# A change to a kernel

A Trainium2 kernel in Tile. Each change is traced through the code before it is run; then its result is given, and at the end why.

## The inputs

From the reference program:

~~~python
D_MODEL = 1024
BATCH = 1
SEQ = 256
DEPTH = 1
HEAD_DIM = 64
N_HEADS_FOX = 8
N_HEADS_MOBA = 8
FOX_WIDTH = N_HEADS_FOX * HEAD_DIM
MOBA_WIDTH = N_HEADS_MOBA * HEAD_DIM
MIX_WIDTH = FOX_WIDTH + MOBA_WIDTH
IN_WIDTH = 3 * FOX_WIDTH + 3 * MOBA_WIDTH + N_HEADS_FOX
Q_BLOCK = 128
MOBA_BLOCK = 256
MOBA_TOPK = 3
MOBA_Q_CHUNK = 64
NUM_BUCKETS = 32
MAX_DISTANCE = 128
N_EXPERTS = 32
TOP_K = 4
D_EXPERT = D_MODEL
SWIGLU_LIMIT = 7.0
SWIGLU_ALPHA = 1.702
EXPERT_ROW_BLOCK = 128
RMS_EPS = 1e-6
D_FF = 2816
F_GROUPS = 4
F_GROUP_CH = 128
F_WIDTH = F_GROUPS * F_GROUP_CH
DA_HEADS = 4
DA_HEAD_DIM = 64
DA_V_DIM = 2 * DA_HEAD_DIM
QK_WIDTH = DA_HEADS * 2 * DA_HEAD_DIM
V_WIDTH = DA_HEADS * DA_V_DIM
GATE_WIDTH = 2 * D_MODEL
IN_WIDTH_2 = F_WIDTH + 2 * QK_WIDTH + V_WIDTH + GATE_WIDTH
REL_BUCKETS = 32
REL_MAX_DIST = 128
NORM_EPS = 1e-6
SUBLN_EPS = 1e-5
_drawn_inputs = setup_inputs
def setup_inputs(seed=0):
    out = dict(first_inputs(seed))
    for name, value in second_inputs(seed + 1).items():
        if name != "x":
            out[name + "_2"] = value
    return out
def setup_inputs(seed=0):
    import zlib
    import numpy as np
    out = dict(_drawn_inputs(seed))
    spreads = {}
    factors = {'g_post_ffn': 3.39,
     'b_router': 2.841,
     'b_gate_up': 8.0,
     'b_down': 8.0,
     'ffn1_norm_2': 6.884,
     'mix_norm_2': 4.402,
     'lambda_q2_2': 37.52,
     'lambda_k2_2': 200.0,
     'subln_g_2': 179.325,
     'ffn2_norm_2': 29.562,
     'final_norm_2': 22.516,
     'rel_bias_2': 7.101,
     'lambda_k1_2': 4.118}
    for name, (base, spread) in spreads.items():
        noise = np.random.default_rng([zlib.crc32(name.encode()), seed]).standard_normal(out[name].shape)
        drawn = base * np.exp(spread * noise) if base else spread * noise
        out[name] = jnp.asarray(drawn.astype(out[name].dtype))
    for name, factor in factors.items():
        out[name] = (out[name] * factor).astype(out[name].dtype)
    return out
~~~

## The kernel

This version passes the check below. Parts that the changes do not touch are left out, as marked.

~~~python
import numpy as np
from contextlib import ExitStack
import concourse.bass as bass
import concourse.tile as tile
from concourse import mybir
import concourse._compat as _compat
def _quiet(msg, *args, **kwargs):
    pass
_compat.warn_once_per_call_stack = _quiet
_compat.log.warn_once_per_call_stack = _quiet
try:
    bass.log.warn_once_per_call_stack = _quiet
except Exception:
    pass
F32 = mybir.dt.float32
F32R = mybir.dt.float32r
BF = mybir.dt.bfloat16
I32 = mybir.dt.int32
U8 = mybir.dt.uint8
AF = mybir.ActivationFunctionType
OP = mybir.AluOpType
ET = mybir.EngineType
PSUM = bass.MemoryType.PSUM
AX = mybir.AxisListType
T, D, KD = 256, 1024, 8
NE, SL = 32, 64
FF, NFF = 2816, 22
RING = 6
NEG = -1.0e30
BIG = 1.0e6
_V = {}
# ... lines 32 to 38 left out
NVEC = _n
def _consts():
    p = np.arange(128)
    ident = np.eye(128)
    ones = np.ones((128, 128))
    iota = np.tile(np.arange(64), 2)[None, :] + np.zeros((128, 1))
# ... lines 45 to 74 left out
BID_THR = [1, 2, 3, 4, 5, 6, 7, 8, 12, 16, 23, 32, 46, 64, 91]
OVERFLOW_IFS = True
def build(tc, A, out, dbg=None):
# ... lines 78 to 81 left out
    keep = ctx.enter_context(tc.tile_pool(name="keep", bufs=1))
    rings = []
    def open_ring(n):
        cm = tc.tile_pool(name=f"ring{len(rings)}", bufs=n, reuse_waits="tile")
        rings.append({"cm": cm, "pool": cm.__enter__(), "cap": n, "live": []})
    def close_ring():
        rings.pop()["cm"].__exit__(None, None, None)
    open_ring(4)
    open_ring(RING - 4)
    dram = ctx.enter_context(tc.tile_pool(name="scratch", bufs=1, space=bass.MemoryType.DRAM))
    def dump(name, t):
        if name in dbg:
            nc.sync.dma_start(dbg[name], t)
    xT = keep.tile([128, KD, T], F32, name="xT")
    vecs = keep.tile([128, NVEC], F32, name="vecs")
    c1 = keep.tile([128, 416], F32, name="c1")
    nc.sync.dma_start(vecs, A["vecs"])
    nc.sync.dma_start(c1, A["c1"])
    ident, ones, iota, sel3 = c1[:, 0:128], c1[:, 128:256], c1[:, 256:384], c1[:, 384:416]
    def V(name, j=None):
        a, b = _V[name]
        return vecs[:, a:b] if j is None else vecs[:, a + j:a + j + 1]
    plan = []
    def add(key, src, cols=4096, parts=128):
        plan.append((key, src, cols, parts))
# ... lines 107 to 125 left out
    def plan_ffn(n):
        for c in range(11):
            add((n, "gu", c), A[n + "_gu"][c])
            if c % 2 == 0:
                k0 = 2 * c
                nk = min(4, NFF - k0)
                add((n, "dn", c // 2), A[n + "_wd"][128 * k0:128 * (k0 + nk), :].rearrange("(k p) f -> p k f", p=128),
                    1024 * nk)
# ... lines 134 to 144 left out
    tiles = {}
    state = {"issued": 0, "done": set()}
    first2 = index["ffn1", "gu", 0]
    def fill():
        while state["issued"] < len(plan):
# ... lines 150 to 163 left out
            t = rg["pool"].tile([128, 4096], F32, name="ring")
# ... lines 165 to 170 left out
    def chunk(key):
        return tiles[index[key]]
    def release(key):
        i = index[key]
        tiles.pop(i)
        state["done"].add(i)
        fill()
    def split(pool, src, shape, tag, bufs, pattern=None):
        hi = pool.tile(shape, F32R, name=tag + "h", bufs=bufs)
        lo = pool.tile(shape, F32R, name=tag + "l", bufs=bufs)
        nc.scalar.activation(hi, src, AF.Copy)
        nc.vector.tensor_tensor(lo, src, hi.bitcast(F32), op=OP.subtract)
        return hi, lo
    class Stream:
        def __init__(self, pool, pieces, bufs):
            self.pool, self.pieces, self.bufs = pool, pieces, bufs
            self.made, self.used, self.t = 0, 0, {}
        def _make(self, n):
            while self.made < min(n, len(self.pieces)):
# ... lines 190 to 193 left out
                hi = self.pool.tile([128, 512], F32R, name="wh", bufs=self.bufs)
                lo = self.pool.tile([128, 512], F32R, name="wl", bufs=self.bufs)
# ... lines 196 to 206 left out
        def get(self):
            self._make(self.used + 1)
            self.used += 1
            return self.t.pop(self.used - 1)
        def ahead(self, n=None):
            self._make(self.used + (n or self.bufs - 1))
    def cols(key, kk=KD, tiles_=4):
        out_ = []
        for j in range(tiles_):
            for h in range(kk // 4):
                out_.append((key, lambda c, j=j, h=h: c.rearrange("p (k n) -> p k n", k=kk)[
                    :, 4 * h:4 * h + 4, 128 * j:128 * j + 128], j == tiles_ - 1 and h == kk // 4 - 1))
        return out_
    def krows(key, nk, n=512):
        m = n // 512
        return [(key, lambda c, i=i: c[:, 512 * i:512 * i + 512], i == nk * m - 1) for i in range(nk * m)]
    def mm3(o, wh, wl, mh, ml, start, stop):
        nc.tensor.matmul(o, lhsT=wh, rhs=mh, start=start, stop=False, skip_group_check=True)
        nc.tensor.matmul(o, lhsT=wh, rhs=ml, start=False, stop=False, skip_group_check=True)
        nc.tensor.matmul(o, lhsT=wl, rhs=mh, start=False, stop=stop, skip_group_check=True)
    def rstd_of(pool, ps_sum, n, eps, newton, tags=("rsv", "rsr")):
        v = pool.tile([128, T], F32, name=tags[0], bufs=1)
        nc.vector.tensor_scalar(v, ps_sum, 1.0 / n, eps, op0=OP.mult, op1=OP.add)
        r = pool.tile([128, T], F32, name=tags[1], bufs=1)
        nc.scalar.activation(r, v, AF.Ln)
        nc.scalar.activation(r, r, AF.Exp, scale=-0.5)
        if newton:
            a = pool.tile([128, T], F32, name="sq", bufs=3)
            nc.vector.scalar_tensor_tensor(a, r, -0.5, v, op0=OP.mult, op1=OP.mult)
            nc.vector.tensor_mul(a, a, r)
            nc.vector.scalar_tensor_tensor(r, a, 1.5, r, op0=OP.add, op1=OP.mult)
        return r
    LNEXP = "natural_log_exp_and_others"
    nc.scalar.preload_act_table_set(LNEXP)
    fa = ExitStack()
    pa = fa.enter_context(tc.tile_pool(name="pa", bufs=1, side="right"))
    ps = fa.enter_context(tc.tile_pool(name="psa", bufs=2, space=PSUM))
    c2 = pa.tile([128, 1036], F32, name="c2")
    mask, tri, strict = c2[:, 0:256], c2[:, 256:768], c2[:, 768:896]
    sel16, ab, flip = c2[:, 896:904], c2[:, 904:908], c2[:, 908:1036]
    oh = pa.tile([32, 384], F32, name="st", bufs=2)
    rb = pa.tile([32, 8], F32, name="rb")
    wr = keep.tile([128, KD, NE], F32, name="wr")
    wf = pa.tile([128, KD, 128], F32, name="vb")
    nc.gpsimd.memset(wf, 0.0)
    nc.sync.dma_start(xT, A["xT"])
    def small():
        for i in range(2):
            nc.sync.dma_start(wf[:, :, 8 * i:8 * i + 8], A["win_f"])
        nc.sync.dma_start(c2, A["c2"][:, 0:1036])
        nc.sync.dma_start(oh, A["c2"][0:32, 1036:1420])
        nc.sync.dma_start(rb, A["rel_bias"])
        nc.sync.dma_start(wr, A["w_router"].rearrange("(k p) e -> p k e", p=128))
    state["small"] = small
    fill()
    cs32 = pa.tile([128, KD, 32], F32, name="cs32")
    nc.vector.memset(cs32, 0.0)
    sg = pa.tile([128, KD], F32, name="sg")
# ... lines 265 to 268 left out
    def sumsq_tile(pool, pst, src, k, n=KD, eng="act"):
        sq = pool.tile([128, T], F32, name="sq", bufs=3)
        nc.scalar.activation(sq, src, AF.Square)
        nc.tensor.matmul(pst, lhsT=ones, rhs=sq, start=(k == 0), stop=(k == n - 1), skip_group_check=True)
    pss = ps.tile([128, T], F32, name="mm")
# ... lines 274 to 276 left out
    xr = pa.tile([128, KD, T], F32, name="qkb")
    for k in range(KD):
        nc.vector.tensor_mul(xr[:, k], xT[:, k], rs)
    mod = keep.tile([128, 48], F32, name="mod")
    ada_row = {}
    def ada(j):
        ada_a(j)
        ada_b(j)
    def ada_a(j):
        w = chunk(("ada", j))
        p = ps.tile([128, 512], F32, name="mm")
        for r in range(2):
            for g in range(4):
                k = 4 * r + g
                nc.tensor.matmul(p[32 * g:32 * g + 32], lhsT=cs32[:, k], rhs=w[:, 512 * k:512 * k + 512],
                                 start=(r == 0), stop=(r == 1), skip_group_check=True)
        release(("ada", j))
        ada_row[j] = pa.tile([128, 512], F32, name="row", bufs=1)
        nc.vector.tensor_copy(ada_row[j], p)
    def ada_b(j):
        row = ada_row.pop(j)
        pm = ps.tile([128, 4], F32, name="mm")
        for i in range(4):
            nc.tensor.matmul(pm[:, i:i + 1], lhsT=row[:, 128 * i:128 * i + 128], rhs=ones[:, 0:1],
                             start=True, stop=True)
        b0 = _V["b_ada"][0] + 4 * j
        nc.vector.tensor_add(mod[:, 4 * j:4 * j + 4], pm, vecs[:, b0:b0 + 4])
    for j in range(4):
        ada(j)
    def gain(name, sc0, g):
        a = keep.tile([128, KD], F32, name=name)
        nc.vector.scalar_tensor_tensor(a, mod[:, sc0:sc0 + 8], 1.0, V(g), op0=OP.add, op1=OP.mult)
        return a
    gm = gain("gm", 8, "g_pre_mix")
    biasM = keep.tile([128, 8, T], F32, name="bias8")
    def moba_table():
        pb = ps.tile([8, 384], F32, name="mm")
        nc.tensor.matmul(pb, lhsT=rb, rhs=oh, start=True, stop=True)
        tb = pa.tile([8, 384], F32, name="row", bufs=1)
        nc.vector.tensor_copy(tb, pb)
        tbd = dram.tile([8, 384], F32, name="tbd")
        nc.gpsimd.dma_start(tbd, tb)
        tap = tbd[:, :]
        nc.gpsimd.dma_start(biasM, bass.AP(tensor=tap.tensor, offset=tap.offset, ap=[[1, 128], [384, 8], [1, T]]))
    def moba_flip(i):
        p = ps.tile([128, 2, T], F32, name="mm")
        nc.tensor.matmul(p, lhsT=flip, rhs=biasM[:, 2 * i:2 * i + 2], start=True, stop=True)
        nc.vector.tensor_tensor(biasM[:, 2 * i:2 * i + 2], p, mask[:, None, :].to_broadcast([128, 2, T]), op=OP.add)
    qk, qT, kT, vt = {}, {}, {}, {}
    def proj_out(n):
        qk[n] = pa.tile([128, 2, 4, T], F32, name="qk" + n)
        qT[n], kT[n] = qk[n][:, 0], qk[n][:, 1]
        vt[n] = pa.tile([128, 2, 512], F32, name="v" + n)
# ... lines 330 to 334 left out
        pq_ = cols(("win", g))
# ... lines 336 to 339 left out
    ws = Stream(pa, pieces, 4)
    def proj_tile(st, p, bh, bl, kk=KD):
        for h in range(kk // 4):
            wh, wl = st.get()
            for i in range(4):
                k = 4 * h + i
                s = slice(128 * i, 128 * i + 128)
                mm3(p, wh[:, s], wl[:, s], bh[:, k], bl[:, k], k == 0, k == kk - 1)
            st.ahead()
    def proj_tok(st, pool, bh, bl):
        p = [pool.tile([128, 512], F32, name="mm") for _ in range(2)]
        for k in range(KD):
            wh, wl = st.get()
            for tt in range(2):
                s = slice(128 * tt, 128 * tt + 128)
                mm3(p[tt], bh[:, k, s], bl[:, k, s], wh, wl, k == 0, k == KD - 1)
            st.ahead()
        return p
    bg = keep.tile([96, 3072], BF, name="bg")
    def expert_bias():
        b = chunk(("bexp",))
        for i in range(12):
            s = slice(256 * i, 256 * i + 256)
            nc.gpsimd.tensor_copy(bg[0:96, s], b[0:96, s])
            r = pa.tile([96, 256], F32, name="cumS", bufs=2)
            for g in (32, 64):
                nc.gpsimd.tensor_tensor(r[g:g + 32], b[g:g + 32, s], bg[g:g + 32, s], op=OP.subtract)
                nc.gpsimd.tensor_copy(bg[g:g + 32, s], r[g:g + 32])
                if g == 64:
                    nc.gpsimd.tensor_tensor(r[g:g + 32], r[g:g + 32], bg[g:g + 32, s], op=OP.subtract)
                    nc.gpsimd.tensor_copy(bg[g:g + 32, s], r[g:g + 32])
    def q_tile(n, j):
        p = ps.tile([128, T], F32, name="mm")
        proj_tile(ws, p, hh, hl)
        nc.scalar.activation(qT[n][:, j], p, AF.Copy, scale=0.125)
    def k_tile(n, j):
        p = ps.tile([128, T], F32, name="mm")
        proj_tile(ws, p, hh, hl)
        nc.vector.tensor_copy(kT[n][:, j], p)
    hh = pa.tile([128, KD, T], F32R, name="big_h")
    hl = pa.tile([128, KD, T], F32R, name="big_l")
    for k in range(KD):
        nc.scalar.activation(hh[:, k], xr[:, k], AF.Identity, bias=mod[:, k:k + 1], scale=gm[:, k:k + 1])
        t = pa.tile([128, T], F32, name="sq", bufs=3)
# ... lines 384 to 393 left out
    pf = ps.tile([128, T], F32, name="mm")
    proj_tile(ws, pf, hh, hl)
    z = pa.tile([16, T], F32, name="z")
    az = pa.tile([16, T], F32, name="sq", bufs=3)
    lfT = pa.tile([128, 2, 16], F32, name="lfT")
    cum = {}
    cumB = pa.tile([16, T], F32, name="cumB")
# ... lines 401 to 406 left out
    def forget_sums():
        p = ps.tile([128, 2, 16], F32, name="sc", bufs=2)
        for tt in range(2):
            nc.tensor.transpose(p[:, tt], z[:, 128 * tt:128 * tt + 128], ident[0:16, 0:16])
        nc.vector.tensor_copy(lfT, p)
        pc = ps.tile([16, T], F32, name="sc", bufs=2)
        for tt in range(2):
            nc.tensor.matmul(pc, lhsT=lfT[:, tt], rhs=tri[:, T * tt:T * tt + T], start=(tt == 0), stop=(tt == 1))
        cum["A"] = pa.tile([16, T], F32, name="z")
        nc.vector.tensor_scalar(cum["A"], pc, ab[0:16, 0:1], ab[0:16, 1:2], op0=OP.mult, op1=OP.add)
        nc.vector.tensor_scalar(cumB, pc, ab[0:16, 2:3], ab[0:16, 3:4], op0=OP.mult, op1=OP.add)
    for tt, p in enumerate(proj_tok(ws, ps, hh, hl)):
# ... lines 419 to 421 left out
    PT = {}
    def head(h):
        return ("a", h) if h < 8 else ("b", h - 8)
    def scores(h):
# ... lines 426 to 428 left out
        p = ps.tile([128, 384], F32, name="sc", bufs=2)
        fox = n == "a"
        if fox:
            cs = pa.tile([16, T], F32, name="cumS", bufs=2)
# ... lines 433 to 440 left out
        s = pa.tile([128, 384], F32, name="s", bufs=2)
        nm = pa.tile([128, 2], F32, name="nm", bufs=2)
        sm = pa.tile([128, 2], F32, name="sm", bufs=4)
# ... lines 444 to 452 left out
    def trans(h):
        s, _ = PT[h]
        pt = ps.tile([128, 384], F32, name="pt", bufs=1)
        for i in range(3):
            nc.tensor.transpose(pt[:, 128 * i:128 * i + 128], s[:, 128 * i:128 * i + 128], ident)
        st_[h] = pa.tile([128, 384], F32, name="st", bufs=2)
        if h % 2:
            nc.scalar.activation(st_[h], pt, AF.Copy)
        else:
            nc.vector.tensor_copy(st_[h], pt)
    def pv(h):
        n, hd = head(h)
        _, sm = PT.pop(h)
        st = st_.pop(h)
        if h % 2 == 0:
            pmix[h // 2] = (ps.tile([128, 2, 128], F32, name="mix", bufs=1),
                            pa.tile([128, 2, 128], F32, name="mix", bufs=4))
# ... lines 470 to 479 left out
    def mixT(j):
        _, mx = pmix.pop(j)
        pt = ps.tile([128, T], F32, name="vv", bufs=2)
        for i in range(2):
            nc.tensor.transpose(pt[:, 128 * i:128 * i + 128], mx[:, i], ident)
        nc.scalar.activation(mh[:, j], pt, AF.Copy)
        nc.vector.tensor_tensor(ml[:, j], pt, mh[:, j].bitcast(F32), op=OP.subtract)
# ... lines 487 to 489 left out
    for h in range(17):
        if h < 16:
            scores(h)
        if h == 8:
            mh = pa.tile([128, KD, T], F32R, name="big_h")
            ml = pa.tile([128, KD, T], F32R, name="big_l")
            expert_bias()
        if h < 8:
# ... lines 498 to 500 left out
            if h == 0:
                pvb = [ps.tile([128, 512], F32, name="vv", bufs=2) for _ in range(2)]
# ... lines 503 to 527 left out
    gtm = keep.tile([128, KD], F32, name="gtm")
    nc.vector.tensor_mul(gtm, mod[:, 16:24], V("g_post_mix"))
    gf = gain("gf", 32, "g_pre_ffn")
    gtf = keep.tile([128, KD], F32, name="gtf")
    nc.vector.tensor_mul(gtf, mod[:, 40:48], V("g_post_ffn"))
    ys = pa.tile([128, KD, T], F32, name="qka")
    pss = ps.tile([128, T], F32, name="sc", bufs=2)
    late = []
    for nt in range(KD):
        p = ps.tile([128, T], F32, name="mm")
        proj_tile(ws, p, mh, ml)
        sq = pa.tile([128, T], F32, name="sq", bufs=3)
# ... lines 540 to 544 left out
    nc.tensor.matmul(pss, lhsT=ones, rhs=late.pop(0), start=False, stop=True, skip_group_check=True)
    rs = rstd_of(pa, pss, D, 1e-6, True)
    pss = ps.tile([128, T], F32, name="sc", bufs=2)
# ... lines 548 to 553 left out
    h2 = pa.tile([128, KD, T], F32, name="qkb")
    for k in range(KD):
        t = pa.tile([128, T], F32, name="sq", bufs=3)
        nc.vector.tensor_mul(t, xT[:, k], rs)
        nc.scalar.activation(h2[:, k], t, AF.Identity, bias=mod[:, 24 + k:25 + k], scale=gf[:, k:k + 1])
    posm = keep.tile([128, 2, NE], F32, name="posm")
    gate = keep.tile([128, 2, NE], F32, name="gate")
    cnt = keep.tile([1, NE], I32, name="cnt")
    pl = ps.tile([128, 2, NE], F32, name="mm")
    for tt in range(2):
# ... lines 564 to 566 left out
    lg = pa.tile([128, 2, NE], F32, name="lg")
    nc.vector.tensor_tensor(lg, pl, V("b_router")[:, None, :].to_broadcast([128, 2, NE]), op=OP.add)
    m8 = pa.tile([128, 2, 8], F32, name="m8")
    lr = pa.tile([128, 2, NE], F32, name="lr")
    mk = pa.tile([128, 2, NE], F32, name="mk")
    nm2 = pa.tile([128, 2], F32, name="nm2")
    gs = pa.tile([128, 2], F32, name="gs")
    for tt in range(2):
# ... lines 575 to 579 left out
    pp = ps.tile([128, 2, NE], F32, name="mm")
# ... lines 581 to 583 left out
    pcnt = ps.tile([1, NE], F32, name="mm")
    for tt in range(2):
# ... lines 586 to 588 left out
    nc.vector.tensor_tensor(posm, posm, pp, op=OP.add)
    for tt in range(2):
# ... lines 591 to 594 left out
    for tt in range(2):
        nc.vector.tensor_scalar(gate[:, tt], gate[:, tt], gs[:, tt:tt + 1], None, op0=OP.mult)
    dump("gate", gate); dump("posm", posm)
    h2t = keep.tile([128, 2, D], F32, name="bias8")
    for tt in range(2):
        for c in range(2):
            p = ps.tile([128, 512], F32, name="mm")
# ... lines 602 to 609 left out
    keep2 = ctx.enter_context(tc.tile_pool(name="keep2", bufs=1, side="right"))
# ... lines 611 to 613 left out
    pe = fm.enter_context(tc.tile_pool(name="pe", bufs=1, side="right"))
    ps = fm.enter_context(tc.tile_pool(name="pse", bufs=1, space=PSUM))
    acc = ps.tile([128, KD, T], F32, name="acc", bufs=1)
    sel = pe.tile([128, NE], BF, name="sel")
# ... lines 618 to 620 left out
    def slots(e, r):
        z, nb = ("z", 1) if r else ("", 2)
        po = pe.tile([128, 2], F32, name="po" + z, bufs=nb)
        nc.vector.tensor_scalar(po, posm[:, :, e], float(-(32 + SL * r) if r else 0), None, op0=OP.add)
        S = pe.tile([128, 2, SL], F32, name="S" + z, bufs=nb)
        Sg = pe.tile([128, 2, 128], F32, name="Sg" + z, bufs=nb)
        for tt in range(2):
            nc.vector.tensor_scalar(S[:, tt], iota[:, 0:SL], po[:, tt:tt + 1], None, op0=OP.is_equal)
            nc.vector.tensor_scalar(Sg[:, tt], iota, po[:, tt:tt + 1], gate[:, tt, e:e + 1], op0=OP.is_equal,
                                    op1=OP.mult)
        return S, Sg
    def gather(e, r, pre=None):
        S, Sg = pre or slots(e, r)
        p = ps.tile([128, KD, SL], F32, name="rot", bufs=2)
        for k in range(KD):
            for tt in range(2):
                nc.tensor.matmul(p[:, k], lhsT=h2t[:, tt, 128 * k:128 * k + 128], rhs=S[:, tt], start=(tt == 0),
                                 stop=(tt == 1), skip_group_check=True)
        xe = pe.tile([128, KD, SL], F32, name="xe" + ("z" if r else ""), bufs=1 if r else 2)
        nc.scalar.activation(xe, p, AF.Copy)
        return xe, Sg
    def sgT(Sg, r=0):
        p = ps.tile([128, T], F32, name="rot", bufs=2)
        for tt in range(2):
            nc.tensor.transpose(p[:, 128 * tt:128 * tt + 128], Sg[:, tt], ident)
        s = pe.tile([128, T], F32, name="SgT" + ("z" if r else ""), bufs=1 if r else 2)
        nc.scalar.activation(s, p, AF.Copy)
        return s
    def gate_up(e, xe, r=0):
        pg = ps.tile([128, 512], F32, name="h", bufs=2)
        pl_ = ps.tile([128, 512], F32, name="h", bufs=2)
        lse = sel[0:96, e:e + 1].to_broadcast([96, SL])
        for j in range(4):
            w = chunk(("gu", e, j)).rearrange("p (k f) -> p k f", k=2)
            for i, p in enumerate((pg, pl_)):
                if j == 0:
                    for hf in range(2):
                        c = 1024 * i + 512 * hf
                        nc.tensor.matmul(p[64 * hf:64 * hf + 64], lhsT=lse, rhs=bg[0:96, c:c + 512], start=True,
                                         stop=False, skip_group_check=True)
                for kk in range(2):
                    k = 2 * j + kk
                    for hf in range(2):
                        c = 1024 * i + 512 * hf
                        nc.tensor.matmul(p[64 * hf:64 * hf + 64], lhsT=xe[:, k], rhs=w[:, kk, c:c + 512],
                                         start=False, stop=(k == KD - 1), skip_group_check=True)
        g = pe.tile([128, 512], F32, name="glu", bufs=1)
        nc.vector.tensor_scalar(g, pg, 7.0, None, op0=OP.min)
        s = pe.tile([128, 512], F32, name="sig", bufs=1)
        nc.scalar.activation(s, g, AF.Sigmoid, scale=1.702)
        l = pe.tile([128, 512], F32, name="yz" if r else "lin", bufs=1)
        nc.vector.tensor_scalar(l, pl_, 7.0, -7.0, op0=OP.min, op1=OP.max)
        nc.vector.scalar_tensor_tensor(l, l, 1.0, g, op0=OP.add, op1=OP.mult)
        nc.vector.tensor_mul(l, l, s)
        return l
    def actT(a, t=None):
        p = ps.tile([128, 4, 128], F32, name="rot", bufs=2)
        for j in range(4):
            nc.tensor.transpose(p[:, j], a[:, 128 * j:128 * j + 128], ident)
        if t is None:
            t = pe.tile([128, 4, 128], F32, name="aT", bufs=1)
        nc.scalar.activation(t, p, AF.Copy)
        return t
    def down(e, at, r=0):
        py = ps.tile([128, 512], F32, name="h", bufs=2)
        lse = sel[0:96, e:e + 1].to_broadcast([96, SL])
        for oh_ in range(2):
            c = 2048 + 512 * oh_
            nc.tensor.matmul(py[64 * oh_:64 * oh_ + 64], lhsT=lse, rhs=bg[0:96, c:c + 512], start=True, stop=False,
                             skip_group_check=True)
        for c in range(2):
            w = chunk(("dn", e, c)).rearrange("p (k f) -> p k f", k=4)
            for j in range(4):
                for oh_ in range(2):
                    nc.tensor.matmul(py[64 * oh_:64 * oh_ + 64], lhsT=at[:, j, 64 * c:64 * c + 64],
                                     rhs=w[:, j, 512 * oh_:512 * oh_ + 512], start=False, stop=(c == 1 and j == 3),
                                     skip_group_check=True)
        y = pe.tile([128, 512], F32, name="y" + ("z" if r else ""), bufs=1 if r else 2)
        nc.scalar.activation(y, py, AF.Copy)
        return y
    def combine(y, s):
        for dd in range(4):
            for oh_ in range(2):
                nc.tensor.matmul(acc[:, 4 * oh_ + dd], lhsT=y[64 * oh_:64 * oh_ + 64, 128 * dd:128 * dd + 128],
                                 rhs=s[64 * oh_:64 * oh_ + 64, :], start=False, stop=False, skip_group_check=True)
    def gate_up_q(e, at):
        po = pe.tile([128, 2], F32, name="poz", bufs=1)
        nc.vector.tensor_scalar(po, posm[:, :, e], -64.0, None, op0=OP.add)
        S = pe.tile([128, 2, SL], F32, name="Sz", bufs=1)[:, :, 0:32]
        for tt in range(2):
            nc.vector.tensor_scalar(S[:, tt], iota[:, 0:32], po[:, tt:tt + 1], None, op0=OP.is_equal)
        p = ps.tile([128, KD, 32], F32, name="rot", bufs=2)
        for k in range(KD):
            for tt in range(2):
                nc.tensor.matmul(p[:, k], lhsT=h2t[:, tt, 128 * k:128 * k + 128], rhs=S[:, tt], start=(tt == 0),
                                 stop=(tt == 1), skip_group_check=True)
        xe = pe.tile([128, KD, SL], F32, name="xez", bufs=1)[:, :, 0:32]
        nc.scalar.activation(xe, p, AF.Copy)
        p = ps.tile([128, 512], F32, name="h", bufs=2)
        lse = sel[0:96, e:e + 1].to_broadcast([96, 32])
        for k in range(-1, KD):
            w = chunk(("gu", e, max(k, 0) // 2)).rearrange("p (k f) -> p k f", k=2)
            for g in range(4):
                c = slice(512 * g, 512 * g + 512)
                if k < 0:
                    nc.tensor.matmul(p[32 * g:32 * g + 32], lhsT=lse, rhs=bg[0:96, c], start=True, stop=False,
                                     skip_group_check=True)
                else:
                    nc.tensor.matmul(p[32 * g:32 * g + 32], lhsT=xe[:, k], rhs=w[:, k % 2, c], start=False,
                                     stop=(k == KD - 1), skip_group_check=True)
        g = pe.tile([128, 512], F32, name="glu", bufs=1)[0:64]
        nc.vector.tensor_scalar(g, p[0:64], 7.0, None, op0=OP.min)
        s = pe.tile([128, 512], F32, name="sig", bufs=1)[0:64]
        nc.scalar.activation(s, g, AF.Sigmoid, scale=1.702)
        l = pe.tile([128, 512], F32, name="yz", bufs=1)[0:64]
        nc.vector.tensor_scalar(l, p[64:128], 7.0, -7.0, op0=OP.min, op1=OP.max)
        nc.vector.scalar_tensor_tensor(l, l, 1.0, g, op0=OP.add, op1=OP.mult)
        nc.vector.tensor_mul(l, l, s)
        p = ps.tile([128, 4, 64], F32, name="rot", bufs=2)
        for j in range(4):
            nc.tensor.transpose(p[:, j], l[:, 128 * j:128 * j + 128], ident[0:64, 0:64])
        nc.scalar.activation(at, p, AF.Copy)
    def down_q(e, at):
        po = pe.tile([128, 2], F32, name="poz", bufs=1)
        nc.vector.tensor_scalar(po, posm[:, :, e], -64.0, None, op0=OP.add)
        Sg = pe.tile([128, 2, 128], F32, name="Sgz", bufs=1)
        for tt in range(2):
            nc.vector.tensor_scalar(Sg[:, tt].rearrange("p (g s) -> p g s", g=4),
                                    iota[:, None, 0:32].to_broadcast([128, 4, 32]), po[:, tt:tt + 1],
                                    gate[:, tt, e:e + 1], op0=OP.is_equal, op1=OP.mult)
        p = ps.tile([128, 512], F32, name="h", bufs=2)
        lse = sel[0:96, e:e + 1].to_broadcast([96, 32])
        for o in range(2):
            nc.tensor.matmul(p[64 * o:64 * o + 32], lhsT=lse, rhs=bg[0:96, 2048 + 512 * o:2560 + 512 * o], start=True,
                             stop=False, skip_group_check=True)
        for j in range(4):
            for o in range(2):
                for c in range(2):
                    w = chunk(("dn", e, c)).rearrange("p (k f) -> p k f", k=4)
                    g = 64 * o + 32 * c
                    nc.tensor.matmul(p[g:g + 32], lhsT=at[:, j, 32 * c:32 * c + 32],
                                     rhs=w[:, j, 512 * o:512 * o + 512], start=(c == 1 and j == 0), stop=(j == 3),
                                     skip_group_check=True)
        y = pe.tile([128, 512], F32, name="yz", bufs=1)
        nc.scalar.activation(y, p, AF.Copy)
        return y, sgT(Sg, 1)
    bias2 = keep2.tile([128, 4, 2, T], F32, name="bias2")
    pk = pe.tile([128, T], I32, name="bk1")
    pq = pe.tile([128, 2], I32, name="pq")
    nc.gpsimd.dma_start(pk, bass.AP(tensor=A["pos"].tensor, offset=A["pos"].offset, ap=[[0, 128], [1, T]]))
    nc.gpsimd.dma_start(pq, A["pos"].rearrange("(a p) -> p a", p=128))
    bucket = pe.tile([128, 2, T], BF, name="bucket")
    bscr = {}
    def buckets():
        def hl(t, shape, nm):
            parts = []
            for i, (op, by) in enumerate(((OP.arith_shift_right, 12), (OP.bitwise_and, 4095))):
                ti = pe.tile(shape, I32, name="sq", bufs=3)
                nc.vector.tensor_scalar(ti, t, by, None, op0=op)
                if nm == "pk":
                    tf = pe.tile([128, 512], F32, name=("sig", "lin")[i], bufs=1)[:, 0:T]
                else:
                    tf = pe.tile(shape, F32, name=nm + str(i))
                nc.vector.tensor_copy(tf, ti)
                parts.append(tf)
            hi, lo = parts
            return hi, lo
        kh, kl = hl(pk, [128, T], "pk")
        qh, ql = hl(pq, [128, 2], "pq")
        rel = pe.tile([128, 2, T], F32, name="glu", bufs=1)
        for a in range(2):
            r1 = pe.tile([128, T], F32, name="sq", bufs=3)
            nc.vector.tensor_scalar(r1, kh, qh[:, a:a + 1], 4096.0, op0=OP.subtract, op1=OP.mult)
            nc.vector.tensor_scalar(rel[:, a], kl, ql[:, a:a + 1], None, op0=OP.subtract)
            nc.vector.tensor_add(rel[:, a], rel[:, a], r1)
        n = pe.tile([128, 2, T], F32, name="nrel")
        nc.vector.scalar_tensor_tensor(n, rel, -1.0, rel, op0=OP.mult, op1=OP.max)
        nc.vector.tensor_scalar(bucket, rel, 0.0, 16.0, op0=OP.is_gt, op1=OP.mult)
        bscr["n"] = n
    def bucket_step(i):
        for th in BID_THR[3 * i:3 * i + 3]:
            nc.vector.scalar_tensor_tensor(bucket, bscr["n"], float(th), bucket, op0=OP.is_ge, op1=OP.add)
    def bias_step(b):
        m = pe.tile([128, 2, T], U8, name="bm", bufs=1)
        nc.vector.tensor_scalar(m, bucket, float(b), None, op0=OP.is_equal)
        for h in range(4):
            t0 = _V["rel_bias_2"][0] + 4 * b + h
            val = vecs[:, t0:t0 + 1]
            if b == 0:
                nc.vector.tensor_copy(bias2[:, h], val[:, :, None].to_broadcast([128, 2, T]))
            else:
                nc.vector.copy_predicated(bias2[:, h], m, val[:, :, None].to_broadcast([128, 2, T]))
    steps = [buckets] + [lambda i=i: bucket_step(i) for i in range(5)] + [lambda b=b: bias_step(b) for b in range(32)]
    nxt = gather(0, 0)
    pend = None
    for e in range(NE):
        xe, Sg = nxt
        pre = slots(e + 1, 0) if e + 1 < NE else None
        a = gate_up(e, xe)
        v = nc.values_load(cnt[0:1, e:e + 1], engines=[ET.PE, ET.Activation, ET.DVE], min_val=0, max_val=T,
                           skip_runtime_bounds_check_because="a count of at most 256 tokens")
        more = [pe.tile([128, 4, 128], F32, name=f"aTz{r}") for r in range(1, 4)]
        aq = pe.tile([128, 4, 64], F32, name="aTq")
        with ExitStack() as st:
            st.enter_context(tc.If(v > SL))
            gate_up_q(e, aq)
            for r in range(1, 4):
                st.enter_context(tc.If(v > 32 + SL * r))
                xe2, _ = gather(e, r)
                actT(gate_up(e, xe2, r), more[r - 1])
        for j in range(4):
            release(("gu", e, j))
        if e + 1 < NE:
            nxt = gather(e + 1, 0, pre)
        s = sgT(Sg)
        at = actT(a)
        if pend:
            combine(*pend)
        y = down(e, at)
        pend = (y, s)
        with ExitStack() as st:
            st.enter_context(tc.If(v > SL))
            combine(*down_q(e, aq))
            for r in range(1, 4):
                st.enter_context(tc.If(v > 32 + SL * r))
                s2 = sgT(slots(e, r)[1], r)
                combine(down(e, more[r - 1], r), s2)
        for j in range(2):
            release(("dn", e, j))
        for _ in range(2):
            if steps:
                steps.pop(0)()
    combine(*pend)
    pss = ps.tile([128, T], F32, name="rot", bufs=2)
    nc.scalar.preload_act_table_set(LNEXP)
    for k in range(KD):
        sumsq_tile(pe, pss, acc[:, k], k)
    rs = rstd_of(pe, pss, D, 1e-6, False, ("sig", "lin"))
    for k in range(KD):
        t = pe.tile([128, T], F32, name="sq", bufs=3)
        nc.vector.scalar_tensor_tensor(t, acc[:, k], gtf[:, k:k + 1], rs, op0=OP.mult, op1=OP.mult)
        nc.vector.tensor_add(xT[:, k], xT[:, k], t)
    dump("x2", xT)
# ... lines 864 to 868 left out
    pb2 = fb.enter_context(tc.tile_pool(name="pb2", bufs=1, side="right"))
# ... lines 870 to 894 left out
    def norm_begin(ps_, g, need_ps):
        xh = pb2.tile([128, KD, T], F32R, name="big_h")
        xl = pb2.tile([128, KD, T], F32R, name="big_l")
        pss_ = ps_.tile([128, T], F32, name=need_ps, bufs=2)
# ... lines 899 to 903 left out
        for k in range(KD):
            sq = pb2.tile([128, T], F32, name="sq", bufs=3)
# ... lines 906 to 909 left out
    def ffn(n, g):
        fx = ExitStack()
        ps_ = fx.enter_context(tc.tile_pool(name="ps" + n, bufs=1, space=PSUM))
        pd = ps_.tile([128, KD, T], F32, name="pd", bufs=1)
        pf_ = fx.enter_context(tc.tile_pool(name="pf" + n, bufs=1, side="right"))
# ... lines 915 to 917 left out
        def gu(t):
            p = ps_.tile([128, 2, T], F32, name="gu", bufs=2)
            for i in range(2):
                proj_tile(ws, p[:, i], xh, xl)
            a = pf_.tile([128, 2, T], F32, name="a", bufs=2)
            nc.vector.tensor_tensor(a, p, r[:, None, :].to_broadcast([128, 2, T]), op=OP.mult)
            s = pf_.tile([128, T], F32, name="sl", bufs=2)
            nc.scalar.activation(s, a[:, 0], AF.Silu)
            nc.vector.tensor_mul(a[:, 0], s, a[:, 1])
            act[t] = split(pf_, a[:, 0], [128, T], "act", 3)
        def dn(t):
            ah, al = act.pop(t)
            for h in range(2):
                wh, wl = ws.get()
                for i in range(4):
                    j = 4 * h + i
                    c = slice(128 * i, 128 * i + 128)
                    mm3(pd[:, j], wh[:, c], wl[:, c], ah, al, t == 0 and j % 2 == 0, t == NFF - 1)
                ws.ahead()
# ... lines 937 to 945 left out
    def mixer():
        fx = ExitStack()
        ps_ = fx.enter_context(tc.tile_pool(name="psm", bufs=2, space=PSUM))
        pmx = fx.enter_context(tc.tile_pool(name="pmx", bufs=1, side="right"))
        nc.scalar.preload_act_table_set(LNEXP)
        xh, xl, r = norm_begin(ps_, "mix_norm_2", "mm")
        prt = ps_.tile([128, 2, 128], F32, name="mm")
        for tt in range(2):
            nc.tensor.transpose(prt[:, tt], r[:, 128 * tt:128 * tt + 128], ident)
        rt = pmx.tile([128, 2], F32, name="rt")
        nc.vector.tensor_copy(rt, prt[:, :, 0])
        lm = pmx.tile([128, 2], F32, name="lm")
        lscr = pmx.tile([128, 64], F32, name="lscr")
# ... lines 959 to 964 left out
        nlam = pmx.tile([128, 1], F32, name="nlam")
        nc.vector.tensor_scalar(nlam, lm[:, 0:1], lm[:, 1:2], 0.2, op0=OP.subtract, op1=OP.add)
        nc.vector.tensor_scalar(nlam, nlam, -1.0, None, op0=OP.mult)
        sub = pmx.tile([128, 1], F32, name="sub")
        nc.vector.tensor_scalar(sub, V("subln_g_2"), 1.0 - (0.8 - 0.6), None, op0=OP.mult)
        q2 = pmx.tile([128, 4, T], F32, name="q2")
        k2 = pmx.tile([128, 4, T], F32, name="k2")
        v2 = pmx.tile([128, 2, 512], F32, name="v2")
        u2 = pmx.tile([128, 2, 512], F32, name="u2")
        sig = pmx.tile([128, KD, 2, T], F32, name="sig")
        dft = pmx.tile([128, 1280], F32, name="dft")
        nc.gpsimd.dma_start(dft, A["dft"])
        def pt(evac):
            p = ps_.tile([128, T], F32, name="mm")
            proj_tile(ws, p, xh, xl)
            evac(p)
        def ptok(dst):
            for tt, p in enumerate(proj_tok(ws, ps_, xh, xl)):
                nc.scalar.activation(dst[:, tt], p, AF.Copy, scale=rt[:, tt:tt + 1])
# ... lines 984 to 989 left out
        def sc2(h, qt):
            pr = []
            sm = pmx.tile([128, 2], F32, name="sm2", bufs=3)
            nm = pmx.tile([128, 2], F32, name="nm2", bufs=3)
            pps = [ps_.tile([128, T], F32, name="sc", bufs=2) for _ in range(2)]
# ... lines 995 to 997 left out
            for m in range(2):
                s = pmx.tile([128, T], F32, name="s2", bufs=3)
# ... lines 1000 to 1008 left out
        oh = pmx.tile([128, 4, T], F32R, name="oh")
        ol = pmx.tile([128, 4, T], F32R, name="ol")
        def pv2(h):
            p = ps_.tile([128, 2, T], F32, name="at", bufs=1)
# ... lines 1013 to 1016 left out
            at = pmx.tile([128, 2, T], F32, name="atT", bufs=2)
            nc.scalar.activation(at, p, AF.Copy)
            po = ps_.tile([128, 2, T], F32, name="ot", bufs=1)
# ... lines 1020 to 1022 left out
            sq = pb2.tile([128, T], F32, name="sq", bufs=3)
            nc.scalar.activation(sq, po[:, 0], AF.Square)
            o = pmx.tile([128, T], F32, name="o", bufs=1)
# ... lines 1026 to 1031 left out
        yh = pmx.tile([128, 4, T], F32R, name="yh")
        yl = pmx.tile([128, 4, T], F32R, name="yl")
        def fourier(g):
            c = dft
            p = ps_.tile([128, 2, T], F32, name="at", bufs=1)
# ... lines 1037 to 1041 left out
            v = pmx.tile([128, 2, T], F32, name="atT", bufs=2)
            nc.vector.tensor_copy(v, p)
            po = ps_.tile([128, 2, T], F32, name="ot", bufs=1)
# ... lines 1045 to 1069 left out
        gh = pb2.tile([128, KD, T], F32R, name="big_h")
        gl = pb2.tile([128, KD, T], F32R, name="big_l")
        for nt in range(KD):
            p = ps_.tile([128, 2, T], F32, name="mm")
            proj_tile(ws, p[:, 0], yh, yl, 4)
            proj_tile(ws, p[:, 1], oh, ol, 4)
            m = pmx.tile([128, 2, T], F32, name="mg", bufs=1)
# ... lines 1077 to 1080 left out
        for nt in range(KD):
            p = ps_.tile([128, T], F32, name="mm")
# ... lines 1083 to 1090 left out
    psl = fb.enter_context(tc.tile_pool(name="psl", bufs=1, space=PSUM))
    pss = psl.tile([128, T], F32, name="mm")
# ... lines 1093 to 1102 left out
def _colchunks(w, n=512):
    K, N = w.shape
    return np.ascontiguousarray(w.reshape(K // 128, 128, N // n, n).transpose(2, 1, 0, 3)).reshape(
        N // n, 128, K // 128 * n)
def _perpart(v):
    return np.ascontiguousarray(v.reshape(-1, 128).T)
def _rows(v):
    return np.broadcast_to(v.reshape(1, -1), (128, v.size))
# ... lines 1111 to 1147 left out
def kernel(**inputs):
# ... lines 1149 to 1152 left out
    args = {n[3:]: nc.dram_tensor(n, v.shape, mybir.dt.from_np(v.dtype), kind="ExternalInput").ap()
            for n, v in arrays.items()}
    out = nc.dram_tensor("out_0", (KD, 128, T), F32, kind="ExternalOutput").ap()
# ... lines 1156 to 1161 left out
~~~

## The check

Each version is built for the chip and then run in the instruction-level simulator with its race detector on. The run must end, and the outputs must be finite and agree with the reference within bounds. A version can fail by a data race, a semaphore race, a deadlock, NaN or inf, wrong values, a read of memory that it has not written, or a refusal by the build. The simulator fills memory that was never written with NaN and refuses most reads of bytes that still belong to an earlier tile. Tile gives a tile its slot at its first write; tiles of one tag take their slots in the order in which the code first writes them, while other ready work may be reordered; a deadlock over slots is found when the kernel is built. The race detector takes semaphore waits and drains, with what follows from them, as order. Queue order serves between TensorE's matmuls and transposes, except in the row-tile case below; on another engine it does not order a compute instruction's write after an earlier compute instruction's read, whatever the distance. It also counts as data races, when nothing orders them, two engines on one PSUM bank and 32-partition quadrant, reads included; two matmuls from different row tiles of one tiling mode into one bank and quadrant; and two Pool instructions in which different Q7 cores both read or both write the same 16 partitions, the cores being counted from each operand's start partition. A wait on an engine's compute instruction covers its earlier compute instructions. Most reads of SBUF or PSUM bytes last written under another tensor's name are refused, padding included.

## Change 1, to the kernel above

~~~diff
--- before.py
+++ after.py
@@ -629,16 +629,17 @@
             nc.vector.tensor_scalar(Sg[:, tt], iota, po[:, tt:tt + 1], gate[:, tt, e:e + 1], op0=OP.is_equal,
                                     op1=OP.mult)
         return S, Sg
-    def gather(e, r, pre=None):
-        S, Sg = pre or slots(e, r)
-        p = ps.tile([128, KD, SL], F32, name="rot", bufs=2)
-        for k in range(KD):
-            for tt in range(2):
-                nc.tensor.matmul(p[:, k], lhsT=h2t[:, tt, 128 * k:128 * k + 128], rhs=S[:, tt], start=(tt == 0),
-                                 stop=(tt == 1), skip_group_check=True)
-        xe = pe.tile([128, KD, SL], F32, name="xe" + ("z" if r else ""), bufs=1 if r else 2)
-        nc.scalar.activation(xe, p, AF.Copy)
-        return xe, Sg
+    def gather(S):
+        p = ps.tile([128, 512], F32, name="rot", bufs=2)
+        for tt in range(2):
+            for h in range(2):
+                nc.tensor.matmul(p[64 * h:64 * h + 64], lhsT=S[:, tt], rhs=h2t[:, tt, 512 * h:512 * h + 512],
+                                 start=(tt == 0), stop=(tt == 1), skip_group_check=True)
+        x = pe.tile([128, 512], F32, name="glu", bufs=1)
+        nc.scalar.activation(x, p, AF.Copy)
+        return x
+    def gatherT(x, r=0):
+        return actT(x, pe.tile([128, 4, 128], F32, name="xe" + ("z" if r else ""), bufs=1 if r else 2))
     def sgT(Sg, r=0):
         p = ps.tile([128, T], F32, name="rot", bufs=2)
         for tt in range(2):
@@ -646,7 +647,7 @@
         s = pe.tile([128, T], F32, name="SgT" + ("z" if r else ""), bufs=1 if r else 2)
         nc.scalar.activation(s, p, AF.Copy)
         return s
-    def gate_up(e, xe, r=0):
+    def gate_up(e, xe, r=0, hook=None):
         pg = ps.tile([128, 512], F32, name="h", bufs=2)
         pl_ = ps.tile([128, 512], F32, name="h", bufs=2)
         lse = sel[0:96, e:e + 1].to_broadcast([96, SL])
@@ -662,8 +663,10 @@
                     k = 2 * j + kk
                     for hf in range(2):
                         c = 1024 * i + 512 * hf
-                        nc.tensor.matmul(p[64 * hf:64 * hf + 64], lhsT=xe[:, k], rhs=w[:, kk, c:c + 512],
+                        nc.tensor.matmul(p[64 * hf:64 * hf + 64], lhsT=xe[:, k % 4, 64 * (k // 4):64 * (k // 4) + 64], rhs=w[:, kk, c:c + 512],
                                          start=False, stop=(k == KD - 1), skip_group_check=True)
+            if hook and j == 2:
+                hook()
         g = pe.tile([128, 512], F32, name="glu", bufs=1)
         nc.vector.tensor_scalar(g, pg, 7.0, None, op0=OP.min)
         s = pe.tile([128, 512], F32, name="sig", bufs=1)
@@ -703,22 +706,31 @@
             for oh_ in range(2):
                 nc.tensor.matmul(acc[:, 4 * oh_ + dd], lhsT=y[64 * oh_:64 * oh_ + 64, 128 * dd:128 * dd + 128],
                                  rhs=s[64 * oh_:64 * oh_ + 64, :], start=False, stop=False, skip_group_check=True)
-    def gate_up_q(e, at):
+    def slots_q(e, n, shape, tag, g=None):
         po = pe.tile([128, 2], F32, name="poz", bufs=1)
         nc.vector.tensor_scalar(po, posm[:, :, e], -64.0, None, op0=OP.add)
-        S = pe.tile([128, 2, SL], F32, name="Sz", bufs=1)[:, :, 0:32]
+        S = pe.tile(shape, F32, name=tag, bufs=1)
         for tt in range(2):
-            nc.vector.tensor_scalar(S[:, tt], iota[:, 0:32], po[:, tt:tt + 1], None, op0=OP.is_equal)
-        p = ps.tile([128, KD, 32], F32, name="rot", bufs=2)
-        for k in range(KD):
-            for tt in range(2):
-                nc.tensor.matmul(p[:, k], lhsT=h2t[:, tt, 128 * k:128 * k + 128], rhs=S[:, tt], start=(tt == 0),
-                                 stop=(tt == 1), skip_group_check=True)
-        xe = pe.tile([128, KD, SL], F32, name="xez", bufs=1)[:, :, 0:32]
-        nc.scalar.activation(xe, p, AF.Copy)
-        p = ps.tile([128, 512], F32, name="h", bufs=2)
+            nc.vector.tensor_scalar(S[:, tt, 0:32 * n].rearrange("p (g s) -> p g s", g=n),
+                                    iota[:, None, 0:32].to_broadcast([128, n, 32]), po[:, tt:tt + 1],
+                                    None if g is None else gate[:, tt, e:e + 1], op0=OP.is_equal,
+                                    **({} if g is None else {"op1": OP.mult}))
+        return S
+    def gather_q(e, xe):
+        S = slots_q(e, 1, [128, 2, SL], "Sz")
+        p = ps.tile([128, 2, T], F32, name="rot", bufs=2)
+        for tt in range(2):
+            for g in range(4):
+                nc.tensor.matmul(p[32 * g:32 * g + 32, 0], lhsT=S[:, tt, 0:32], rhs=h2t[:, tt, T * g:T * g + T],
+                                 start=(tt == 0), stop=(tt == 1), skip_group_check=True)
+        x = pe.tile([128, T], F32, name="SgTz", bufs=1)
+        nc.scalar.activation(x, p[:, 0], AF.Copy)
+        for c in range(2):
+            nc.tensor.transpose(p[:, 1, 128 * c:128 * c + 128], x[:, 128 * c:128 * c + 128], ident)
+        nc.scalar.activation(xe, p[:, 1], AF.Copy)
+    def gate_up_q(e, xe, p, ks):
         lse = sel[0:96, e:e + 1].to_broadcast([96, 32])
-        for k in range(-1, KD):
+        for k in ks:
             w = chunk(("gu", e, max(k, 0) // 2)).rearrange("p (k f) -> p k f", k=2)
             for g in range(4):
                 c = slice(512 * g, 512 * g + 512)
@@ -726,28 +738,24 @@
                     nc.tensor.matmul(p[32 * g:32 * g + 32], lhsT=lse, rhs=bg[0:96, c], start=True, stop=False,
                                      skip_group_check=True)
                 else:
-                    nc.tensor.matmul(p[32 * g:32 * g + 32], lhsT=xe[:, k], rhs=w[:, k % 2, c], start=False,
+                    x = 128 * (k % 2) + 32 * (k // 2)
+                    nc.tensor.matmul(p[32 * g:32 * g + 32], lhsT=xe[:, x:x + 32], rhs=w[:, k % 2, c], start=False,
                                      stop=(k == KD - 1), skip_group_check=True)
+    def act_q(p, l):
         g = pe.tile([128, 512], F32, name="glu", bufs=1)[0:64]
         nc.vector.tensor_scalar(g, p[0:64], 7.0, None, op0=OP.min)
         s = pe.tile([128, 512], F32, name="sig", bufs=1)[0:64]
         nc.scalar.activation(s, g, AF.Sigmoid, scale=1.702)
-        l = pe.tile([128, 512], F32, name="yz", bufs=1)[0:64]
         nc.vector.tensor_scalar(l, p[64:128], 7.0, -7.0, op0=OP.min, op1=OP.max)
         nc.vector.scalar_tensor_tensor(l, l, 1.0, g, op0=OP.add, op1=OP.mult)
         nc.vector.tensor_mul(l, l, s)
+    def down_q(e, l):
         p = ps.tile([128, 4, 64], F32, name="rot", bufs=2)
         for j in range(4):
             nc.tensor.transpose(p[:, j], l[:, 128 * j:128 * j + 128], ident[0:64, 0:64])
+        at = pe.tile([128, 4, 64], F32, name="aTq")
         nc.scalar.activation(at, p, AF.Copy)
-    def down_q(e, at):
-        po = pe.tile([128, 2], F32, name="poz", bufs=1)
-        nc.vector.tensor_scalar(po, posm[:, :, e], -64.0, None, op0=OP.add)
-        Sg = pe.tile([128, 2, 128], F32, name="Sgz", bufs=1)
-        for tt in range(2):
-            nc.vector.tensor_scalar(Sg[:, tt].rearrange("p (g s) -> p g s", g=4),
-                                    iota[:, None, 0:32].to_broadcast([128, 4, 32]), po[:, tt:tt + 1],
-                                    gate[:, tt, e:e + 1], op0=OP.is_equal, op1=OP.mult)
+        st = sgT(slots_q(e, 4, [128, 2, 128], "Sgz", 1), 1)
         p = ps.tile([128, 512], F32, name="h", bufs=2)
         lse = sel[0:96, e:e + 1].to_broadcast([96, 32])
         for o in range(2):
@@ -763,9 +771,9 @@
                                      skip_group_check=True)
         y = pe.tile([128, 512], F32, name="yz", bufs=1)
         nc.scalar.activation(y, p, AF.Copy)
-        return y, sgT(Sg, 1)
+        return y, st
     bias2 = keep2.tile([128, 4, 2, T], F32, name="bias2")
-    pk = pe.tile([128, T], I32, name="bk1")
+    pk = pe.tile([128, 512], I32, name="aT", bufs=1)[:, 0:T]
     pq = pe.tile([128, 2], I32, name="pq")
     nc.gpsimd.dma_start(pk, bass.AP(tensor=A["pos"].tensor, offset=A["pos"].offset, ap=[[0, 128], [1, T]]))
     nc.gpsimd.dma_start(pq, A["pos"].rearrange("(a p) -> p a", p=128))
@@ -775,7 +783,7 @@
         def hl(t, shape, nm):
             parts = []
             for i, (op, by) in enumerate(((OP.arith_shift_right, 12), (OP.bitwise_and, 4095))):
-                ti = pe.tile(shape, I32, name="sq", bufs=3)
+                ti = pe.tile([128, 512], I32, name="y", bufs=2)[:, 0:shape[1]]
                 nc.vector.tensor_scalar(ti, t, by, None, op0=op)
                 if nm == "pk":
                     tf = pe.tile([128, 512], F32, name=("sig", "lin")[i], bufs=1)[:, 0:T]
@@ -789,7 +797,7 @@
         qh, ql = hl(pq, [128, 2], "pq")
         rel = pe.tile([128, 2, T], F32, name="glu", bufs=1)
         for a in range(2):
-            r1 = pe.tile([128, T], F32, name="sq", bufs=3)
+            r1 = pe.tile([128, 512], F32, name="y", bufs=2)[:, 0:T]
             nc.vector.tensor_scalar(r1, kh, qh[:, a:a + 1], 4096.0, op0=OP.subtract, op1=OP.mult)
             nc.vector.tensor_scalar(rel[:, a], kl, ql[:, a:a + 1], None, op0=OP.subtract)
             nc.vector.tensor_add(rel[:, a], rel[:, a], r1)
@@ -810,43 +818,55 @@
                 nc.vector.tensor_copy(bias2[:, h], val[:, :, None].to_broadcast([128, 2, T]))
             else:
                 nc.vector.copy_predicated(bias2[:, h], m, val[:, :, None].to_broadcast([128, 2, T]))
-    steps = [buckets] + [lambda i=i: bucket_step(i) for i in range(5)] + [lambda b=b: bias_step(b) for b in range(32)]
-    nxt = gather(0, 0)
+    steps = [lambda i=i: bucket_step(i) for i in range(5)] + [lambda b=b: bias_step(b) for b in range(32)]
+    S, Sg = slots(0, 0)
+    x = gather(S)
+    xe = gatherT(x)
+    buckets()
     pend = None
     for e in range(NE):
-        xe, Sg = nxt
-        pre = slots(e + 1, 0) if e + 1 < NE else None
-        a = gate_up(e, xe)
+        nxt = slots(e + 1, 0) if e + 1 < NE else None
         v = nc.values_load(cnt[0:1, e:e + 1], engines=[ET.PE, ET.Activation, ET.DVE], min_val=0, max_val=T,
                            skip_runtime_bounds_check_because="a count of at most 256 tokens")
         more = [pe.tile([128, 4, 128], F32, name=f"aTz{r}") for r in range(1, 4)]
-        aq = pe.tile([128, 4, 64], F32, name="aTq")
+        xq = pe.tile([128, T], F32, name="xq")
+        lq = pe.tile([64, 512], F32, name="lq")
+        pq_ = ps.tile([128, 512], F32, name="rot", bufs=2)
+        def hook():
+            with tc.If(v > SL):
+                gather_q(e, xq)
+                gate_up_q(e, xq, pq_, range(-1, 6))
+        a = gate_up(e, xe, 0, hook)
+        with tc.If(v > SL):
+            gate_up_q(e, xq, pq_, range(6, 8))
+            act_q(pq_, lq)
         with ExitStack() as st:
-            st.enter_context(tc.If(v > SL))
-            gate_up_q(e, aq)
             for r in range(1, 4):
                 st.enter_context(tc.If(v > 32 + SL * r))
-                xe2, _ = gather(e, r)
-                actT(gate_up(e, xe2, r), more[r - 1])
+                actT(gate_up(e, gatherT(gather(slots(e, r)[0]), r), r), more[r - 1])
         for j in range(4):
             release(("gu", e, j))
-        if e + 1 < NE:
-            nxt = gather(e + 1, 0, pre)
+        if nxt:
+            x = gather(nxt[0])
         s = sgT(Sg)
         at = actT(a)
+        if nxt:
+            xe = gatherT(x)
         if pend:
             combine(*pend)
         y = down(e, at)
         pend = (y, s)
         with ExitStack() as st:
             st.enter_context(tc.If(v > SL))
-            combine(*down_q(e, aq))
+            combine(*down_q(e, lq))
             for r in range(1, 4):
                 st.enter_context(tc.If(v > 32 + SL * r))
                 s2 = sgT(slots(e, r)[1], r)
                 combine(down(e, more[r - 1], r), s2)
         for j in range(2):
             release(("dn", e, j))
+        if nxt:
+            Sg = nxt[1]
         for _ in range(2):
             if steps:
                 steps.pop(0)()
@@ -854,10 +874,12 @@
     pss = ps.tile([128, T], F32, name="rot", bufs=2)
     nc.scalar.preload_act_table_set(LNEXP)
     for k in range(KD):
-        sumsq_tile(pe, pss, acc[:, k], k)
+        sq = pe.tile([128, 512], F32, name="y", bufs=2)[:, 0:T]
+        nc.scalar.activation(sq, acc[:, k], AF.Square)
+        nc.tensor.matmul(pss, lhsT=ones, rhs=sq, start=(k == 0), stop=(k == KD - 1), skip_group_check=True)
     rs = rstd_of(pe, pss, D, 1e-6, False, ("sig", "lin"))
     for k in range(KD):
-        t = pe.tile([128, T], F32, name="sq", bufs=3)
+        t = pe.tile([128, 512], F32, name="y", bufs=2)[:, 0:T]
         nc.vector.scalar_tensor_tensor(t, acc[:, k], gtf[:, k:k + 1], rs, op0=OP.mult, op1=OP.mult)
         nc.vector.tensor_add(xT[:, k], xT[:, k], t)
     dump("x2", xT)
~~~

### Trace

1. The diff, hunk by hunk.
 - `gather(S)`: rot bank [128,512], copied to tag `glu`; `gatherT` transposes it into `xe`/`xez`, now [128,4,128].
 - `gate_up`: a `hook` after j == 2; new `xe` indexing.
 - `slots_q`, `gather_q`: tags `poz`, `Sz`/`Sgz`, `SgTz`, one rot bank, output `xq`.
 - `gate_up_q` takes `p` and a range `ks`; `act_q` writes `lq`; `down_q` makes `aTq` itself and calls `sgT` earlier.
 - `pk` moves to tag `aT`; `ti` and `r1` move to tag `y`.
 - Loop: `buckets()` before it, `values_load` before `gate_up`, `pq_` in rot, two Ifs on `v > SL`, the r-Ifs on their own.
 - Tail: `sq` and `t` move to tag `y`.

2. `gather` layout. `lhsT=S[:, tt]` has K=128, M=64; `rhs` is 512 wide; the output is `p[64*h:64*h+64]`. So p[64h+s, c] holds feature 512h+c of slot s. `actT` puts `x[:, 128j:128j+128]` at p[d, j, 64h+s], feature 512h+128j+d, that is k = 4h+j. `gate_up` reads `xe[:, k % 4, 64 * (k // 4):...]`: k=0 gives j 0, columns 0-63; k=5 gives j 1, columns 64-127; k=7 gives j 3, columns 64-127. All agree.

3. Do two `start` matmuls in one bank destroy each other's sums? Order: (tt0,h0) start, (tt0,h1) start, (tt1,h0) add, (tt1,h1) add. The Trainium skill's PSUM page says the clear covers the bank times the quadrants written: h0 owns quadrants 0-1, h1 owns 2-3. Disjoint, and 512 fp32 is exactly one bank. All 128 partitions are written before `nc.scalar.activation(x, p, AF.Copy)`.

4. `gather_q`. The matmuls write `p[32*g:32*g+32, 0]` from `h2t[:, tt, T*g:T*g+T]`, one quadrant each, so the starts stay apart. x[32g+s, c] is feature 256g+c. The transposes put x's column block c into `p[:, 1, 128c:...]`: p[d, 1, 128c+32g+s] is feature 256g+128c+d, k = 2g+c. The reader uses `x = 128 * (k % 2) + 32 * (k // 2)`: k=0 gives 0, k=5 gives 128+64=192, k=7 gives 224, ending at 256. They agree. Only `S[:, tt, 0:32]` is written, and only that is read.

5. Can the transposes collide with ACT reading `p[:, 0]` of the same bank? They consume `x`, which ACT's copy of `p[:, 0]` produces, so PE waits for that read to complete. The second copy reads `p[:, 1]`, after the transposes. Data dependencies order every pair of engines on this bank.

6. Does the hook damage the open sums in `pg` and `pl_`? Those are in the two `h` banks; the hook writes only rot banks, and a start clears only its own bank. `pq_` likewise remains open between the two Ifs while j=3 writes `h`. `range(-1, 6)` covers the bias and k 0..5 from chunks 0..2; `range(6, 8)` covers k 6,7 from chunk 3, with `stop` at 7. Each quadrant gets one start, at k=-1. The gu chunks are released after these Ifs and the r-Ifs.

7. Rot slots, two. PSUM: `acc` is 128 x 8 KiB, four banks; rot two, `h` two; eight in all. In the hook the first write of `gather_q`'s p precedes the first write of `pq_`. One takes slot A, the other B. Both older holders (at e=0, only `gather(S)` and `gatherT`; later, tiles of the previous iteration including its If blocks) are evacuated by copies earlier in code. `pq_` is freed by the reads in `act_q`; the next rot first write is the r-loop's `gather` or `gather(nxt[0])`, after it. Then gather, sgT, actT and gatherT each are evacuated at once. `down_q` takes rot for its transposes, then for `sgT`, again singly. No wait points forward at e=0, 15 or 31; at e=31 `nxt` is None and gather is skipped.

8. `glu`, one slot. `gather(nxt[0])` writes x; `sgT` and `actT(a)` do not touch glu; `gatherT(x)` reads x; the next glu writer is the next `gate_up`, after the hook, and the hook uses no glu. In the r-loop x is consumed by `gatherT` before `gate_up` writes g. At the start, `rel` in `buckets()` follows `gatherT(x)`. `act_q`'s g follows the first g's readers, which end with the products forming `a`. No cycle.

9. Other single slots. `SgTz`: `gather_q`'s x is read by its own transposes; then `st` lives until `combine(*down_q(...))`; then each `s2` until its combine. `Sz`, `Sgz` and `poz` are consumed in the call. `yz` holds r-gate_up's l, consumed by `actT`, then down's y. `sig` in `act_q` follows gate_up's s; `lin` holds `a`, which the Ifs do not overwrite because r uses `yz`. `xq` and `lq` are written and read once per iteration. All chains run forward.

10. `xe`, two slots: xe(e) is read in gate_up(e), xe(e+1) is written after it. `Sg`: `s = sgT(Sg)` uses e's, `Sg = nxt[1]` is set afterwards, so slots(e+2) reuses a slot already read. The index stays in phase.

11. Unwritten reads through the Ifs: when v <= 64 neither `xq`, `pq_` nor `lq` is written, and their readers are guarded by the same condition on the same v. The r-Ifs start at `v > 96`, which implies `v > 64`; nesting r=2,3 is unchanged. Slots: main 0..63, q 64..95, r=1 from 96 (`-(32 + SL * r)`). Coverage has no hole. `more[r-1]` is written under the same conditions that read it. The loaded value now precedes gate_up, on PE, ACT and DVE, the only engines inside the Ifs.

12. `buckets()` on its new tags. `pk` is 1 KiB of `aT`'s 2 KiB, written by DMA; its readers are in `hl`, before the first `actT(a)` writes aT (the early `gatherT` passes its own tile). `ti` and `r1` in `y` are each consumed at once, before `down` writes y. `kh`, `kl` in `sig`, `lin` are read before `gate_up(0)`. `bscr["n"]` is set before `bucket_step`. 37 steps fit the 64 pops.

13. Tail: `sq` and `t` alternate over the two y slots; the last `combine(*pend)` has read its y. The DVE reads of `acc` need `rs`, which needs all the ACT squares, so ACT and DVE do not meet on an acc bank.

14. Space: `sq` -3072, `bk1` -1024, `xq` +1024, `lq` +2048: 1024 bytes per partition less. `aTq`, `xez`, `Sz` and `Sgz` keep their sizes.

15. Operands. `act_q`: one PSUM input per DVE instruction; `l`, `g`, `s` all start at partition 0. `lq` is [64,512], transposed with `ident[0:64, 0:64]` to [128,64] per j. `slots_q` with n=1 broadcasts [128,1,32], with n=4 [128,4,32]; `g=1` is a flag selecting the gate multiply. Both row tiles of `combine` go to different acc banks (k 0-3 and 4-7), as K=64 pieces. The matmuls for S and h2t are fp32 with a one-hot operand, so swapping stationary and moving keeps the selected values.

16. Rebinding `pq_`, `x`, `S`, `xe` in `build`: `pq_ = cols(...)` served a Stream already built as `pieces`; `pq`, read by `buckets`, is another name.

17. Weighing: no fault was found. The riskiest new access is `pq_`, one of two rot banks kept open across two Ifs; it closes because `act_q(pq_, lq)` stands before any other rot first write after the hook. What remains open is how the builder treats a tile first written in one If and finished in another, though `more` crosses Ifs likewise. The forecast is a pass.

Verdict before the run: it passes the check (chance of passing: 85 in 100).

### Result

The version passed the check.

## Why change 1 passed

A near version deadlocked:

~~~text
DeadlockException: Deadlock detected!
Tile rot_2449 (needed by I-2440, BassTileConditionalBlock from kernel.py::840) is waiting for a slot of tag 'rot' (without tag= or offset=, a tile's tag is its name) of pool 'pse' (bufs=2); only 1 of that tag's slots is held (by rot_2329), but this control-flow block can't start until as many are free as its body uses.
If the tiles on a line above must be live at the same time, raise bufs= for their tag or give some of them another tag.
  line 1178, in kernel: with tile.TileContext(nc) as tc:
~~~

From that version to this one:

~~~diff
--- before.py
+++ after.py
@@ -838,8 +838,8 @@
                 gate_up_q(e, xq, pq_, range(-1, 6))
         a = gate_up(e, xe, 0, hook)
-        with ExitStack() as st:
-            st.enter_context(tc.If(v > SL))
+        with tc.If(v > SL):
             gate_up_q(e, xq, pq_, range(6, 8))
             act_q(pq_, lq)
+        with ExitStack() as st:
             for r in range(1, 4):
                 st.enter_context(tc.If(v > 32 + SL * r))
~~~

The riskiest place is `pq_`, one of the two `rot` slots. It is first written inside the hook's `tc.If(v > SL)` and last read by `act_q(pq_, lq)`.

In this version the second `with tc.If(v > SL):` holds only `gate_up_q(e, xq, pq_, range(6, 8))` and `act_q(pq_, lq)`. Neither opens a new `rot` tile. The block ends after the last read of `pq_`, so both slots can be free when `tc.If(v > 32 + SL * r)` starts. Its body calls `gather` and `actT`, each of which takes `rot`.

The near version nested those r-blocks inside the same If as `act_q`. By the message, a control-flow block cannot start until as many slots are free as its body uses. Here only one slot was held, by `rot_2329`, and it still blocked the start. The message names only the tile, not the source variable, but the code leaves only `pq_`: it is the one `rot` tile written before the waiting block whose last reader then stood inside the `tc.If(v > SL)` that encloses the r-blocks.

The deciding rule comes from the message. The fix is the dedent that puts `with ExitStack() as st:` after the closed If. The deadlock was found while building, so the near version gives no program.

On a chip. No chip run of this version is shown, and a pass in the simulator leaves that open.

The trace in hindsight. The forecast was right. Step 7 decided it, with step 17: they rested the pass on `act_q` reading `pq_` before the next `rot` first write. The reasons were incomplete, though. The same order of first writes also holds in the near version, which deadlocked, so order alone does not close the risk. What closes it is that the If with the last read of `pq_` has ended before the r-blocks, which need both `rot` slots, start. Step 17 left open a tile written in one If and finished in another; the result settles that the builder takes it here. Recounts hold: four `acc` banks, 37 steps against 64 pops, 1024 bytes less. Step 17 admitted a guess about the builder.

To carry over. When a PSUM tile is kept open across Tile If blocks, check that no block whose body first writes that tag without using that tile needs more slots than are free at its start, counting that tile as still held until the If that contains its last read has ended.
